# A change to a kernel

A Trainium2 kernel in raw Bass. Each change is traced through the code before it is run; then its result is given, and at the end why.

## The inputs

From the reference program:

~~~python
D_MODEL = 1024
BATCH = 1
SEQ = 512
DEPTH = 1
CTX_LEN = 256
GRID_W = 64
D_MIX = D_MODEL
D_ATTN = D_MIX // 2
D_CONV = D_MIX - D_ATTN
HEAD_DIM = 64
N_Q_HEADS = D_ATTN // HEAD_DIM
N_KV_HEADS = 2
GROUP = N_Q_HEADS // N_KV_HEADS
ROPE_AXIS_DIM = HEAD_DIM // 2
ROPE_THETA = 10000.0
Q_BLOCK = 128
CONV_WIDTH = 31
CONV_PAD = (CONV_WIDTH - 1) // 2
EPS = 1e-6
Q_LO, Q_HI = 0, D_ATTN
K_LO, K_HI = Q_HI, Q_HI + N_KV_HEADS * HEAD_DIM
V_LO, V_HI = K_HI, K_HI + N_KV_HEADS * HEAD_DIM
ZA_LO, ZA_HI = V_HI, V_HI + D_ATTN
GLU_LO, GLU_HI = ZA_HI, ZA_HI + 2 * D_CONV
ZC_LO, ZC_HI = GLU_HI, GLU_HI + D_CONV
D_IN = ZC_HI
N_MIXERS = 2
MIX_WIDTH = 3 * D_MODEL // 4
MEM_WIDTH = D_MODEL - MIX_WIDTH
MEM_HEADS = 4
MEM_HEAD_DIM = MEM_WIDTH // MEM_HEADS
MEM_TOKENS = 256
RWKV_HEADS = MIX_WIDTH // HEAD_DIM
DECAY_LORA = 64
ICLR_LORA = 64
GATE_LORA = 128
RWKV_COLS = 3 * MIX_WIDTH + DECAY_LORA + ICLR_LORA + GATE_LORA
RWKV_IN = RWKV_COLS + MEM_WIDTH
D_FF = 4 * D_MODEL
def setup_inputs(seed=0):
    out = dict(first_inputs(seed))
    for name, value in second_inputs(seed + 1).items():
        if name != "x":
            out[name + "_2"] = value
    return out
def setup_inputs(seed=0):
    import zlib
    import numpy as np
    out = dict(_drawn_inputs(seed))
    spreads = {}
    factors = {'ctx': 3.117,
     'b_mod': 2.964,
     'q_norm_w': 8.0,
     'k_norm_w': 8.0,
     'conv_b': 7.034,
     'conv_ln_w': 3.613,
     'conv_ln_b': 8.0,
     'b_pw': 5.864,
     'mem_norm_g_2': 8.0,
     'mem_q_norm_g_2': 8.0,
     'mem_k_norm_g_2': 8.0,
     'rw_w2_2': 4.837,
     'rw_a0_2': 3.578,
     'rw_k_k_2': 11.239,
     'rw_lnx_g_2': 11.696,
     'rw_lnx_b_2': 55.264,
     'norm_ffn_g_2': 3.637,
     'rw_r_k_2': 3.107}
    for name, (base, spread) in spreads.items():
        noise = np.random.default_rng([zlib.crc32(name.encode()), seed]).standard_normal(out[name].shape)
        drawn = base * np.exp(spread * noise) if base else spread * noise
        out[name] = jnp.asarray(drawn.astype(out[name].dtype))
    for name, factor in factors.items():
        out[name] = (out[name] * factor).astype(out[name].dtype)
    return out
~~~

## The kernel

This version passes the check below. Parts that the changes do not touch are left out, as marked.

~~~python
from contextlib import ExitStack
import numpy as np
import concourse.bass as bass
from concourse import mybir
F32 = mybir.dt.float32
F32R = mybir.dt.float32r
ALU = mybir.AluOpType
ACT = mybir.ActivationFunctionType
AX = mybir.AxisListType.X
P = 128
D = 1024
DK = D // P
S = 512
SC = 256
SM = 256
DH = 64
NQ = 4
CK = 4
TAPS = 31
PAD = (TAPS - 1) // 2
SKEYS = SC + S
# ... lines 22 to 34 left out
GRID_W = 64
EPS = 1e-6
GN_EPS = 64e-5
DECAY = float(np.exp(-0.5))
KK_LEAST = 1e-24
KK_SCALE = 2.0 ** 16
SIG_MOST = 1e18
RING = 6
SBUF_AT, SBUF_WORDS = 4160, 57344
LINE = 64
QT = S // P
STEPS = NQ * QT
MTILES = S // P
MUNITS = 2 * MTILES
MU_AMID, MU_BEHIND = {0: 0, 1: 2, 2: 3, 4: 5}, {0: 1, 3: 4}
MU_SOLVE = len(MU_AMID) + len(MU_BEHIND)
MU_CHAIN = MU_SOLVE + 1
MU_STEPS = (1, 2, 3, 4)
MIXED_AT = {2: [0], 3: [1, 2], 4: [3]}
ROTATE_7 = -1
TURN_LAG, VALUE_LAG = 2, 3
PROBS, TURNED = 2 * VALUE_LAG, 4
TURN_HALF = KT // 2
STEP_TAPS = [2, 3, 4, 5, 5, 5, 5, 6]
CONV_TILES = {12: 0, 13: 1, 14: 2, 15: 3}
# ... lines 60 to 77 stand in the diff
       ("conv_b", 4), ("ln_w", 4), ("ln_b", 4), ("b_pw", 4), ("conv_w", 4 * TAPS), ("mu", 20),
       ("w0", 6), ("a0", 6), ("k_k", 6), ("k_a", 6), ("r_k", 6), ("lnx_g", 6), ("lnx_b", 6),
       ("g_mix", 8), ("g_ffn", 8), ("g_mem", 8), ("mqn", 1), ("mkn", 1), ("cc", 16)]
AT = {}
_n = 0
for _k, _w in VEC:
    AT[_k] = _n
    _n += _w
NVEC = -(-_n // LINE) * LINE
LORA_AT, G2_AT = NVEC, NVEC + 768
NSMALL = NVEC + 2 * 768
MU_WDAD, MU_GD, MU_PAIR = 0, 1, 2
GROUP_COLS = 32
TAB = [("cos", S), ("sin", S), ("reset", S), ("rot", P), ("heads", P), ("ident", P),
       ("eye", C), ("before", C), ("upto", C), ("m1", C), ("m1t", C)] + [(f"m{b}", C) for b in LEVELS] + [("ones", P), ("pick", 4)]
TAT = {}
_n = 0
for _k, _w in TAB:
    TAT[_k] = (_n, _w)
    _n += _w
NTAB = _n
EARLY = ("a0", "g0", "a1", "g1")
EARLY_BEFORE = {"a0": 0, "g0": 1, "a1": 2, "g1": 3}
FILLER_BANK = 3
BEFORE_SUMS = 16
BEFORE_TURN = {0: 2, 1: 2}
BEHIND_TURN = 4
IN_BLOCKS = ([f"{x}{i}" for i in range(CK) for x in "ag"] + ["k", "v"] + [f"q{j}" for j in range(NQ)]
             + [f"zc{i}" for i in range(CK)] + [f"za{j}" for j in range(NQ)])
BLOCKS = ([n for k in range(DK)
           for n in [f"shift{k}", f"scale{k}"] + [x for x in EARLY if EARLY_BEFORE[x] == k]]
          + IN_BLOCKS[len(EARLY):] + [f"gate{k}" for k in range(DK)] + ["pw0", "pw1"]
# ... lines 110 to 118 left out
SPLIT = IN_BLOCKS + BLOCKS[BLOCK_AT["out0"]:]
# ... lines 120 to 141 left out
def beside_level(p, b):
    n = LEVELS.index(b)
    if p + 1 == NP:
        return {0: [f"gm_{p - 1}"], 1: [f"gv_{p - 1}"], 3: [f"gg_{p - 1}"]}.get(n, []), []
    ahead = {1: [f"v_{p + 1}"], 2: [f"gg_{p - 1}"] * (p > 0), 3: [f"gv_{p - 1}"] * (p > 0),
             4: [f"w_{p + 2}", f"A_{p + 2}"] * (p + 2 < NP)}.get(n, [])
    behind = {0: [f"gm_{p - 1}"] * (p > 0), 2: [f"mv_{p}"], 3: [f"bon_{p + 1}"], 4: [beside_chain(p, "k")]}.get(n, [])
    return ahead, behind
QZ_BLOCKS = [f"q{j}" for j in range(NQ)] + [f"zc{i}" for i in range(CK)] + [f"za{j}" for j in range(NQ)]
CTX_TILE = 5
def split_beside(n):
    if n < OWN_BUFFERS + 2:
        return {1: [OWN_BUFFERS], 2: [OWN_BUFFERS + 1], 5: [OWN_BUFFERS + 2], 6: [OWN_BUFFERS + 3]}.get(n, [])
    return [n + 2] * (n + 2 < len(IN_BLOCKS))
def psum_order():
    o = [("x_sum", 1, 2)]
    def modulated(k):
        if k < DK:
            o.append((f"m{k}", 1, 4 + k % 2))
    def modulated_turn(k):
        if k < DK:
            o.append((f"mt{k}", 1, 6 + k % 2))
# ... lines 164 to 166 left out
    def early(x):
        o.append((x, 1, EARLY.index(x)))
# ... lines 169 to 178 left out
    early("g1")
    modulated_turn(5)
    for k in range(4, DK):
        modulated(k + 2)
        modulated_turn(k + 2)
    for n, x in enumerate(IN_BLOCKS[len(EARLY):2 * CK]):
        o.append((x, 1, 4 + n))
        if n == 0:
            o.append(("ctx_sum", 1, 7))
    rotation = [None]
    def add(*names):
        o.extend((n, 1, rotation[0]) for n in names)
    add("kx", "kc", "hs0", "rot0", "hs1", "vx")
    for n, x in enumerate(QZ_BLOCKS):
        add(x)
        if n == 0:
            add("v_hi")
        elif n <= NQ:
            add(f"hs{1 + n}", f"rot{n}")
    o.append(("v_lo", 1, 7))
    for u in range(STEPS + VALUE_LAG):
        if u < STEPS:
            for h in range(2):
                o.append((f"s{u}_{h}", 2, 2 * h))
        t, v = u - TURN_LAG, u - VALUE_LAG
# ... lines 204 to 213 stand in the diff
    o.extend([("pw2", 1, 4), ("pw3", 1, 7)])
    add(*(f"out{m}" for m in range(5)), "mem_sum", *(f"out{m}" for m in range(5, DK)))
    add("kmem0", "h1_sum", "kmem1", "wdad", "hs6", "gd", "hs7")
    side = [0]
    def aside(*names):
        for n in names:
            o.append((n, 1, side_banks[0][side[0] % len(side_banks[0])]))
            side[0] += 1
    side_banks = [(4, 5)]
    def memory_unit(i):
        if i < MUNITS:
            aside(*(f"e{i}_{h}" for h in range(HEADS)))
        if 0 <= i - MAHEAD < MUNITS:
            aside(f"et{i - MAHEAD}")
        v = i - MAHEAD - 1
        if 0 <= v < MUNITS and v % MTILES == 0:
            o.append((f"mo{v // MTILES}", 1, 7))
    add(*(f"{x}_0" for x in "kwAr"), "vmem", "v_0", "kks_0", "bon_0", *(f"{x}_1" for x in "wAkr"), "kks_1")
    for p in range(NP):
        final = p == NP - 1
        if final:
            side_banks[0] = (4, 5, 4, 6, 5, 4, 6, 5, 4) + (6, 5, 4) * MUNITS
            side[0] = 0
        o.extend([(f"nf_{p}", 2, 0), (f"na_{p}", 2, 2), (f"ka_{p}", 2, 6)])
        o.extend((f"{x}_{p}", 1, n) for n, x in zip((0, 1, 4, 5), ("ta", "tb", "tk", "tv")))
# ... lines 239 to 257 left out
        o.append((f"gr_{p}", 2, 2))
        o.append((f"f_{p}", 2, 0))
        o.append((f"yu_{p}", 2, 4 if final else 6))
# ... lines 261 to 263 left out
        for n in CHAIN:
# ... lines 265 to 267 left out
            o.append((f"h_{p}_{n}", 1, n % 2))
            if n == CHAIN[1]:
                o.append((f"yh_{p}", 1, 2))
            if n == G and p == NP - 2:
                o.append(("hs8", 1, 3))
# ... lines 273 to 276 left out
    o.append(("mix0", 1, 5))
    for n, x in enumerate(("gm", "gv", "gg")):
        o.append((f"{x}_{NP - 1}", 1, n % 2))
    o.append(("mix1", 1, 4))
    for n in range(DK - PAIR_MIX):
        o.append((f"mix{PAIR_MIX + n}", 1, (0, 1, 2, 3, 6, 7)[n]))
# ... lines 283 to 295 left out
def psum_plan():
    last, fulls, frees, at, plan = [None] * 8, [0] * 8, [0] * 8, 0, {}
    for name, n, pinned in psum_order():
# ... lines 299 to 301 left out
        before = []
        for b in range(here, here + n):
            if last[b] is not None and last[b] not in before:
                before.append(last[b])
# ... lines 306 to 310 left out
def last_product(block):
# ... lines 312 to 315 left out
    return {"k": "kc", "v": "v_lo", "pw0": "pw1",
            "pw1": "pw3"}.get(block, block)
def build(nc, small, tables, xT, ctxT, memT, weights, saved, outT):
    plan = psum_plan()
    with ExitStack() as ctx:
# ... lines 321 to 343 left out
        HS = sb("head_squares", P, 2, S)
        HR = sb("head_rstd", P, 2, S)
# ... lines 346 to 351 left out
        SMALLT = sb("small_temps", P, 112 + 2 * STEPS, line=8)
# ... lines 353 to 365 left out
        CV = region(4 * S, CK, S)
        CTX = region(12 * S, DK, SC)
        PT = region(8 * S, TURNED, SKEYS)
        at = 16 * S
        GLU = region(at, CK, S + 2 * PAD); at += -(-CK * (S + 2 * PAD) // LINE) * LINE
        QD = region(at, NQ, S)
# ... lines 372 to 375 left out
        PR.append(region(at + NQ * S, SKEYS)); at += 2 * NQ * S
# ... lines 377 to 380 left out
        ZC = region(at, CK, S); at += CK * S
        MEM = region(at, DK, SM)
        ZA = region(at, NQ, S); at += NQ * S
        CTS = [region(at, S), region(14464 - S, S)]; at += S
        MODROW = T1
        CTXSQ = region(16 * S, DK, SC)
# ... lines 387 to 391 left out
        AR.append(region(at, 2, NC, C)); at += 2 * S
# ... lines 393 to 416 left out
        NORML = over("norm_squares_low", "head_squares", S, P, S)
        assert sums_at + 2 * S + P == 21632
        KKL = over("key_squares_low", "head_squares", 0, P, S)
# ... lines 420 to 425 left out
        QHI = over("queries_high", "work", 20608, P, NQ, S)
        QLO = over("queries_low", "work", 10368, P, NQ, S)
# ... lines 428 to 437 left out
        WH.append(over("out_weights_high", "work", 0, P, 2, D))
        WL.append(over("out_weights_low", "work", 16 * S, P, 2, D))
        WH.append(over("pair_weights_high", "ring", 2 * D, P, 2, D))
        WL.append(over("pair_weights_low", "ring", 4 * D, P, 2, D))
        WH.append(over("weights_high", "work", 2 * FH_TILES * S, P, 2, D))
        WL.append(over("weights_low", "work", 2 * FH_TILES * S + 2 * D, P, 2, D))
        OUTH = over("gated_high", "normed", 0, P, DK, S)
        low_at = {4: ("memory_keys_values", 0), 5: ("memory_keys_values", S), 6: ("work", 14 * S), 7: ("work", 15 * S)}
        low_at.update({k: ("work", 20608 + k * S) for k in range(NQ)})
# ... lines 447 to 458 left out
        def col(name, i=0, rows=slice(0, P)):
            return SV[rows, AT[name] + i:AT[name] + i + 1]
# ... lines 461 to 484 left out
        INVERSE = SMALLT[:, 112:112 + 2 * STEPS]
# ... lines 486 to 500 left out
        head_sq, head_rs = sem("head_squares_ready"), sem("head_rstd_ready")
# ... lines 502 to 536 left out
        def bank(name, w=None, rows=slice(0, P)):
            b, n = plan[name][:2]
            return psum[rows, b * S:b * S + (w or n * S)]
# ... lines 540 to 543 left out
        def is_free(name):
            return free[plan[name][0]], plan[name][3]
# ... lines 546 to 551 left out
        def split_used(q):
            name = SPLIT[q]
            if not name.startswith("down"):
                return is_full({"k": "kx", "v": "vx"}.get(name, name))
# ... lines 556 to 564 left out
        sigmoids = ([(f"g{i}", True, is_free(f"a{i}")) for i in range(CK)]
                    + [(f"zc{i}", False, is_free(f"zc{i}")) for i in range(CK)]
                    + [(f"za{j}", False, is_free(f"za{j}")) for j in range(NQ)]
                    + [(f"conv{i}", False, (conv_act, i + 1)) for i in range(CK)]
# ... lines 569 to 571 left out
        for n, (name, frees, _) in enumerate(sigmoids):
            kept += not frees
            sig_at[name] = (n, is_free(name) if frees else (sig_exp, kept))
        heads = ([("kx", (k_ready, 1)), ("kc", is_free("kc"))] + [(f"q{j}", (q_ready, j + 1)) for j in range(NQ)]
# ... lines 576 to 580 left out
        def _(sp):
# ... lines 582 to 587 left out
            for b, name in enumerate(BLOCKS):
# ... lines 589 to 593 left out
                if name == "out6":
                    sp.wait_ge(*is_free(f"pw{CK - 1}"))
                    sp.wait_ge(*is_free(f"o{NQ - 1}"))
# ... lines 597 to 638 left out
        def _(pe):
# ... lines 640 to 722 left out
            def modulated_turn(k):
                if k >= DK:
                    return
                filler(BEFORE_TURN.get(k, 0))
# ... lines 727 to 773 left out
            for x in IN_BLOCKS[len(EARLY):2 * CK]:
                in_product(x, x)
                if x == IN_BLOCKS[len(EARLY)]:
                    pe.wait_ge(ctx_summed, 1)
                    one("ctx_sum", tab("ones"), CTXSQ[:, 0, :], SC)
            in_product("k", "kx")
            pe.wait_ge(ctx_ready, 1)
            pe.wait_ge(token_tables_in, 16)
            project("k", "kc", lambda k: CTX[:, k, :], SC)
            head_sums(0)
            rotate(0, "kx")
            head_sums(1, SC)
            in_product("v", "vx")
            for n, x in enumerate(QZ_BLOCKS):
# ... lines 788 to 794 left out
                elif n <= NQ:
# ... lines 796 to 798 left out
            out = take("v_lo", SC)
            for t in range(SC // P):
# ... lines 801 to 809 left out
            def spread_inverse(j):
                out = take(f"spread{j}")
                pe.wait_ge(inverse_ready, QT * (j + 1))
                for qt in range(QT):
                    for h in range(2):
                        i = 2 * (QT * j + qt) + h
                        ins = pe.matmul(out[h * DH:(h + 1) * DH, qt * P:(qt + 1) * P],
                                        INVERSE[:, i:i + 1].to_broadcast([P, DH]), tab("ident"), start=True, stop=True)
                full_inc(ins, f"spread{j}")
            def pointwise(n):
                wt = loaded(f"pw{n // 2}")
                out = take(f"pw{n}")
                for k in range(CK):
                    pe.wait_ge(conv_act, k + 1)
                    at = (n % 2 * CK + k) * P
                    ins = pe.matmul(out, wt[:, at:at + P], CV[:, k, :], start=k == 0, stop=k == CK - 1)
                full_inc(ins, f"pw{n}")
            def beside_attention(i):
                name, lo, hi = BESIDE_ATTENTION.get(i, (None, 0, 0))
# ... lines 829 to 839 left out
                if name[:6] == "spread":
                    spread_inverse(int(name[6]))
# ... lines 842 to 848 left out
                for k in range(lo, hi):
                    pe.wait_ge(conv_out, CK if k == CK - 1 else CK - 1)
                    ins = pe.matmul(outs["beside"], tab("ones"), CV[:, k, :], start=k == 0, stop=k == CK - 1)
                if hi == CK:
                    full_inc(ins, name)
            pe.wait_ge(k_low, 1)
            pe.wait_ge(*is_free("v_hi"))
            def score_pair(u):
                j, qt = divmod(u, QT)
                pe.wait_ge(q_low, j + 1)
                s = [take(f"s{u}_{h}") for h in range(2)]
                for lo, hi in ((0, S), (S, SKEYS)):
                    for h in range(2):
                        rows = slice(h * DH, (h + 1) * DH)
                        at = slice(qt * P, (qt + 1) * P)
                        pe.matmul(s[h][:, lo:hi], QHI[rows, j, at], KH[rows, lo:hi], start=True, stop=False)
                        pe.matmul(s[h][:, lo:hi], QHI[rows, j, at], KL[rows, lo:hi], start=False, stop=False)
                        ins = pe.matmul(s[h][:, lo:hi], QLO[rows, j, at], KH[rows, lo:hi], start=False, stop=True)
                        if hi == SKEYS:
                            full_inc(ins, f"s{u}_{h}")
            def turn_probs(t, h):
                pe.wait_ge(*is_free(f"s{t}_{h}"))
                for x in range(2):
                    turn(f"pt{t}_{h}_{x}", TURN_HALF,
                         PR[(2 * t + h) % PROBS][:, x * TURN_HALF * P:(x + 1) * TURN_HALF * P])
            def value_pair(v, o):
                j, qt = divmod(v, QT)
                for x in range(2):
                    pe.wait_ge(*is_free(f"pt{v}_1_{x}"))
                for t in range(KT):
                    for h in range(2):
                        last = pe.matmul(o[h * DH:(h + 1) * DH, qt * P:(qt + 1) * P],
                                         VT[:, t, h * DH:(h + 1) * DH],
                                         PT[:, (2 * v + h) % TURNED, t * P:(t + 1) * P],
                                         start=t == 0, stop=t == KT - 1)
                        if qt == QT - 1 and t == KT - 1:
                            full_inc(last, f"o{j}")
            for u in range(STEPS + VALUE_LAG):
                if u < STEPS:
                    score_pair(u)
# ... lines 889 to 896 stand in the diff
                    if v % QT == 0:
                        o = take(f"o{v // QT}")
# ... lines 899 to 904 stand in the diff
            def gated_tile(n, k):
                pe.wait_ge(out_low, n + 1)
            for m in range(DK):
                if m == 5:
                    pe.wait_ge(mem_summed, 1)
                    one("mem_sum", tab("ones"), MEMSQ[:, 0, :], SM)
                full_inc(split_product(f"out{m}", take(f"out{m}"), lambda k: OUTH[:, k, :], lambda k: OUTL[k][:],
                                       order=OUT_ORDER, each=gated_tile if m == 0 else None), f"out{m}")
            def memory_keys(i, lo, hi):
                if lo == 0:
                    outs[i] = take(f"kmem{i}", SM)
                for k in range(lo, hi):
                    last = pe.matmul(outs[i], MEMW[:, i, k * P:(k + 1) * P], MEM[:, k, :], start=k == 0, stop=k == DK - 1)
                if hi == DK:
                    full_inc(last, f"kmem{i}")
            def memory_values(lo, hi):
                if lo == 0:
                    outs["vmem"] = take("vmem")
                for n in range(lo, hi):
                    t, k = divmod(n, DK)
                    last = pe.matmul(outs["vmem"][:, t * SM:(t + 1) * SM], MEM[:, k, t * P:(t + 1) * P],
                                     MEMW[:, 2 + k // 4, (k % 4) * SM:(k % 4 + 1) * SM],
                                     start=k == 0, stop=k == DK - 1)
                if hi == MT * DK:
                    full_inc(last, "vmem")
# ... lines 930 to 1136 left out
            for p in range(NP):
# ... lines 1138 to 1149 left out
                for b in LEVELS:
# ... lines 1151 to 1156 left out
                    if p == NP - 1:
# ... lines 1158 to 1163 left out
                        memory_unit(MU_AMID.get(LEVELS.index(b)))
# ... lines 1165 to 1181 left out
                    if p == NP - 1:
                        memory_unit(MU_BEHIND.get(LEVELS.index(b)))
# ... lines 1184 to 1286 left out
        def _(act):
# ... lines 1288 to 1297 left out
            def sigmoid(name, src, out=None, bias=0.0, scale=-1.0, rows=slice(0, P)):
                sigmoid_start(name, src, bias, scale, rows)
                sigmoid_end(name, out, rows)
            def sigmoid_start(name, src, bias=0.0, scale=-1.0, rows=slice(0, P)):
                n, exp_done = sig_at[name]
                if n >= 2 and sigmoids[n - 2][2] is not None:
                    act.wait_ge(*sigmoids[n - 2][2])
                act.activation(SG[rows, n % 2, :], src, ACT.Exp, bias=bias, scale=scale).then_inc(exp_done[0], 1)
            def sigmoid_end(name, out=None, rows=slice(0, P)):
                n, _ = sig_at[name]
                e = SG[rows, n % 2, :]
                act.wait_ge(sig_den, n + 1)
                link(act.activation(e, e, ACT.Ln))
                act.activation(e if out is None else out, e, ACT.Exp, scale=-1.0).then_inc(sig_out, 1)
            def head_norm(name, w=S, weight=None, rot_before=None):
                head_squares(name, w, weight, rot_before)
                head_rstd(name, w)
            def head_squares(name, w=S, weight=None, rot_before=None):
                n = head_at[name]
                act.wait_ge(*is_full(name))
                act.activation(HS[:, n % 2, 0:w], bank(name, w), ACT.Square).then_inc(head_sq, 1)
                if weight is not None:
                    if rot_before is not None:
                        act.wait_ge(*is_free(rot_before))
                    free_inc(act.activation(QW[:, 0:w], bank(name, w), ACT.Copy, scale=weight), name)
            def head_rstd(name, w=S):
                n = head_at[name]
                if n >= 2:
                    act.wait_ge(*heads[n - 2][1])
                rms(f"hs{n}", HR[:, n % 2, 0:w], w, 1.0 / DH, EPS, head_rs)
# ... lines 1328 to 1365 left out
                act.wait_ge(x_scaled, k + 1)
                act.activation(UH[:, k, :], U[:, k, :], ACT.Identity, bias=MOD[:, 0, k, 0:1]).then_inc(u_high, 1)
            modulated_rows(0)
            weights_high(0)
            modulated_high(0)
            modulated_rows(1)
            for k in range(DK):
                if k < len(EARLY) - 1:
                    weights_high(k + 1)
                modulated_high(k + 1)
                modulated_rows(k + 2)
                if k == CTX_TILE:
                    act.wait_ge(ctx_in, 16)
                    act.activation(CTXSQ, CTX, ACT.Square).then_inc(squares, 1)
            weights_high(4)
            weights_high(5)
            def first_taps(i):
                act.wait_ge(*is_free(f"a{i}"))
                w = [col("conv_w", i * TAPS + t) for t in range(OWN_TAPS)]
                act.activation(CV[:, i, :], GLU[:, i, 0:S], ACT.Identity, bias=col("conv_b", i), scale=w[0])
                if i > 1:
                    act.wait_ge(conv_out, i - 1)
                act.activation(CTS[i % 2], GLU[:, i, 1:1 + S], ACT.Copy, scale=w[1]).then_inc(conv_begun, 1)
            for n, x in enumerate(IN_BLOCKS):
                for q in split_beside(n):
# ... lines 1391 to 1397 stand in the diff
                    first_taps(FIRST_TAPS.index(n))
                if x == "g2":
                    for k in range(DK):
                        act.wait_ge(ctx_scaled, k + 1)
# ... lines 1402 to 1409 stand in the diff
                if x == "q0":
                    copy_out("v_hi", flat[:, SC:SKEYS], S)
                if x[0] == "q":
                    if x == "q0":
                        act.wait_ge(consts_ready, 1)
                    head_squares(x, weight=QN8, rot_before=f"rot{x[1]}")
                if n > SPLIT_AT["q0"] and n <= SPLIT_AT["q0"] + NQ:
                    head_rstd(IN_BLOCKS[n - 1])
                if x == "q1":
                    act.wait_ge(*is_free("kc"))
                    act.activation(KH[:], KTT, ACT.Copy).then_inc(k_high, 1)
                if SPLIT_AT["q0"] + 1 < n <= SPLIT_AT["q0"] + 1 + NQ:
                    j = n - SPLIT_AT["q0"] - 2
                    act.wait_ge(q_ready, j + 1)
                    act.activation(QHI[:, j, :], QD[:, j, :], ACT.Copy).then_inc(q_high, 1)
                if x[0] == "z":
                    act.wait_ge(*is_full(x))
                    sigmoid(x, bank(x))
            def exp_scores(i, out, name, w):
                free_inc(act.activation(out, bank(name, w), ACT.Exp,
                                        bias=NEGMAX[:, i % 4:i % 4 + 1],
                                        accum_out=ROWSUM[:, i % 4:i % 4 + 1]), name)
            def exp_pair(u, h):
                i = 2 * u + h
                act.wait_ge(negmax, i + 1)
                if i >= PROBS:
                    before = i - PROBS
                    act.wait_ge(*is_full(f"pt{before // 2}_{before % 2}_1"))
                exp_scores(i, PR[i % PROBS], f"s{u}_{h}", SKEYS)
            def turned_out(t, h):
                for x in range(2):
                    copy_out(f"pt{t}_{h}_{x}", PT[:, (2 * t + h) % TURNED, x * TURN_HALF * P:(x + 1) * TURN_HALF * P],
                             TURN_HALF * P)
            copy_out("v_lo", flat[:, 0:SC], SC)
            act.wait_ge(q_low, NQ)
            for u in range(STEPS + TURN_LAG):
                t = u - TURN_LAG
                if t >= 0:
                    turned_out(t, 0)
                if u < STEPS:
                    for h in range(2):
                        exp_pair(u, h)
                if 0 <= t < VECTOR_TURNS:
                    turned_out(t, 1)
                if u == 2:
                    copy_out("gate_m", MODROW)
                if u == 9:
                    act.wait_ge(*is_free("cmean"))
                    act.activation(SQ[:, 0:CK, :], CV, ACT.Square).then_inc(conv_sq, 1)
                if u in CONV_SIGMOIDS:
                    n = CONV_SIGMOIDS[u]
                    act.wait_ge(conv_ln, n + 1)
                    sigmoid(f"conv{n}", CV[:, n, :])
                if u in (SPLIT_OUT, SPLIT_OUT + 1):
                    weights_high(SPLIT_AT["out0"] + u - SPLIT_OUT)
                if u == 11:
                    rms("cvar", RS[:, 1, :], S, 1.0 / (CK * P), EPS, conv_rs)
            act.wait_ge(*is_full(f"pt{STEPS - 1}_1_1"))
            for k in OUT_ORDER:
                if k < NQ - 1:
                    act.wait_ge(*is_free(f"spread{k}"))
                act.wait_ge(*is_free(f"o{k}" if k < NQ else f"pw{k - NQ}"))
# ... lines 1472 to 1486 left out
            for k in range(DK):
                act.wait_ge(normed, 1 + k)
                act.activation(UHX[:, k, :], U[:, k, :], ACT.Copy).then_inc(u_high, 1)
                if k == 3:
                    head_squares("kmem0", SM)
            head_squares("kmem1", SM)
# ... lines 1493 to 1499 left out
            sigmoid("wd", T1[0:DH, :], scale=-2.0, rows=slice(0, DH))
            shift_start("gd", MU_GD, T2)
            act.wait_ge(*is_free("gd"))
            sigmoid("gd_sig", T2, out=SGD)
            for i in range(2):
                head_rstd(f"kmem{i}", SM)
            def memory_unit(i):
                if i is None:
                    return
                if i < MUNITS:
                    if i > MAHEAD:
                        act.wait_ge(*is_full(f"et{i - MAHEAD - 1}"))
                    for h in range(HEADS):
                        act.wait_ge(negmax, 2 * STEPS + 2 * i + h + 1)
# ... lines 1514 to 1519 left out
            def pair_start(p):
                for i, x in enumerate("wA"):
                    act.wait_ge(*is_full(f"{x}_{p}"))
                    act.wait_ge(sig_out, sig_at[f"{x}_{p}"][0] - 1)
                    sigmoid_start(f"{x}_{p}", bank(f"{x}_{p}"), bias=NEG[:, i * NP + p:i * NP + p + 1])
            def pair_inputs(p):
# ... lines 1526 to 1528 left out
                for x, out in (("w", EL), ("A", AV)):
                    sigmoid_end(f"{x}_{p}", out)
# ... lines 1531 to 1540 left out
                if p < 2:
                    act.activation(HS[:, 0, :], K0, ACT.Square, scale=col("k_k", p)).then_inc(kk_sq, 1)
                else:
                    link(act.activation(HS[:, 0, :], K0, ACT.Square, scale=col("k_k", p)))
# ... lines 1545 to 1590 left out
            for p in range(NP):
# ... lines 1592 to 1599 left out
                for b in LEVELS:
# ... lines 1601 to 1609 left out
                    if p == NP - 1:
                        memory_unit(MU_AMID.get(LEVELS.index(b)))
# ... lines 1612 to 1623 left out
                        memory_unit(MU_BEHIND.get(LEVELS.index(b)))
# ... lines 1625 to 1640 left out
                if p == NP - 2:
                    head_norm("qm0")
                    head_norm("qm1")
# ... lines 1644 to 1654 left out
            for q in range(SPLIT_AT["mix0"], len(SPLIT)):
                name = SPLIT[q - 1]
                if name.startswith("mix"):
# ... lines 1658 to 1660 left out
                    act.activation(UH[:, m, :], X[:, m, :], ACT.Copy, scale=col("g_ffn", m)).then_inc(u_high, 1)
# ... lines 1662 to 1673 left out
        def _(vec):
# ... lines 1675 to 1704 left out
            link(vec.tensor_scalar(QN8, col("qn"), DH ** -0.5, None, ALU.mult))
            link(vec.tensor_scalar(MQN8, col("mqn"), DH ** -0.5, None, ALU.mult))
# ... lines 1707 to 1731 left out
            def modulated_columns(k):
# ... lines 1733 to 1737 left out
                link(scaled_product(MOD[:, 1, k, :], MOD[:, 1, k, :], 1.0, col("norm_w", k).to_broadcast([P, 2]), ALU.add))
            def context_scaled(lo, hi):
                vec.wait_ge(rstd, 2)
                for k in range(lo, hi):
                    scaled_product(CTX[:, k, :], CTX[:, k, :], MOD[:, 1, k, 1:2], RS[:, 1, 0:SC]).then_inc(ctx_scaled, 1)
# ... lines 1743 to 1751 left out
                if 2 <= k < len(EARLY):
                    weights_low(k)
            weights_low(4)
            vec.wait_ge(squares, DK // 2 + 1)
            for half in (4, 2, 1):
                ins = vec.tensor_tensor(CTXSQ[:, 0:half, :], CTXSQ[:, 0:half, :], CTXSQ[:, half:2 * half, :], ALU.add)
                if half > 1:
                    link(ins)
            ins.then_inc(ctx_summed, 1)
            weights_low(5)
            vec.wait_ge(zeroed, 2)
            def glu(i):
                s = sigmoid_of(f"g{i}")
                vec.wait_ge(*is_full(f"a{i}"))
                free_inc(vec.tensor_tensor(GLU[:, i, PAD:PAD + S], bank(f"a{i}"), s, ALU.mult), f"a{i}")
            def convolve(i, lo, hi):
                sums = (CV[:, i, :], CTS[i % 2])
                if lo == OWN_TAPS:
                    vec.wait_ge(conv_begun, i + 1)
                for t in range(lo, hi):
                    if t >= OWN_TAPS + 2:
                        vec.wait_ge(vec_step, steps[0] - 1)
                    scaled_sum(sums[t % 2], GLU[:, i, t:t + S], col("conv_w", i * TAPS + t), sums[t % 2]).then_inc(vec_step, 1)
                    steps[0] += 1
# ... lines 1776 to 1792 stand in the diff
                    i, t = at // LATER_TAPS, at % LATER_TAPS + OWN_TAPS
                    n = min(TAPS - t, more)
                    convolve(i, t, t + n)
                    at += n
                    more -= n
                return at
            taps = 0
            for n, x in enumerate(IN_BLOCKS):
                behind = split_beside(n) if n == OWN_BUFFERS else []
                for q in split_beside(n):
                    if q not in behind:
                        weights_low(q)
                more = IN_TAPS[n]
                if x[0] in "gz":
                    denominator(x)
                    if taps:
                        more -= AMID_TAPS
                        taps = convolve_on(taps, AMID_TAPS)
                if x[0] == "g":
                    glu(int(x[1]))
# ... lines 1813 to 1824 stand in the diff
                if SPLIT_AT["q0"] + 2 < n <= SPLIT_AT["q0"] + 2 + NQ:
                    j = n - SPLIT_AT["q0"] - 3
                    vec.wait_ge(q_high, j + 1)
                    vec.tensor_tensor(QLO[:, j, :], QD[:, j, :], QHI[:, j, :].bitcast(F32), ALU.subtract).then_inc(q_low, 1)
                if x[0] == "z":
                    s = sigmoid_of(x)
                    out = ZC if x[1] == "c" else ZA
                    free_inc(vec.tensor_tensor(out[:, int(x[2]), :], bank(x), s, ALU.mult), x)
                if x in ("a2", "g2"):
                    half = "ag".index(x[0]) * DK // 2
                    context_scaled(half, half + DK // 2)
                taps = convolve_on(taps, more)
                for q in behind:
                    weights_low(q)
            def row_max(i, name, w):
                vec.wait_ge(*is_full(name))
                one = slice(i % 4, i % 4 + 1)
                vec.tensor_reduce(NEGMAX[:, one], bank(name, w), AX, ALU.max, negate=True).then_inc(negmax, 1)
            def divide(i):
                at = 2 * i % 4
                for h in range(HEADS):
                    vec.wait_ge(*is_free(f"e{i}_{h}"))
                link(vec.reciprocal(ROWINV[:, at:at + 2], ROWSUM[:, at:at + 2]))
                for h in range(HEADS):
                    probs = MPR[i % (MAHEAD + 1)][:, h * SM:(h + 1) * SM]
                    ins = vec.tensor_scalar(probs, probs, ROWINV[:, at + h:at + h + 1], None, ALU.mult)
                ins.then_inc(probs_scaled, 1)
            def invert_pair(u):
                for h in range(2):
                    vec.wait_ge(*is_free(f"s{u}_{h}"))
                i = 2 * u % 4
                vec.reciprocal(INVERSE[:, 2 * u:2 * u + 2], ROWSUM[:, i:i + 2]).then_inc(inverse_ready, 1)
            def times_inverse_sums(j, x):
                vec.wait_ge(*is_full(f"spread{j}"))
                ins = vec.tensor_tensor(x, bank(f"spread{j}"), x, ALU.mult)
                free_inc(ins, f"spread{j}")
                return ins
            def gated_heads(j):
# ... lines 1863 to 1869 stand in the diff
            def gated_conv(n):
                vec.wait_ge(*is_full(f"pw{n}"))
                free_inc(scaled_product(CAT[:, NQ + n, :], bank(f"pw{n}"), col("b_pw", n), ZC[:, n, :], ALU.add),
                         f"pw{n}")
            vec.wait_ge(*is_free("za3"))
            for u in range(STEPS + VALUE_LAG):
                if u >= QT + VALUE_LAG and (u - VALUE_LAG) % QT == 0:
                    gated_heads((u - VALUE_LAG) // QT - 1)
                if u > PW_FROM:
                    gated_conv(u - PW_FROM - 1)
                if u < STEPS:
                    for h in range(2):
                        row_max(2 * u + h, f"s{u}_{h}", SKEYS)
                if u == 9:
                    vec.wait_ge(*is_full("cmean"))
                    for n in range(CK):
                        ins = scaled_sum(CV[:, n, :], bank("cmean"), -1.0 / (CK * P), CV[:, n, :])
# ... lines 1887 to 1892 stand in the diff
                    vec.tensor_tensor(SQ[:, 0, :], SQ[:, 0, :], SQ[:, 1, :], ALU.add).then_inc(squares_added, 1)
                if u - 1 in SPREAD_AT:
                    j = SPREAD_AT[u - 1]
                    vec.wait_ge(*is_free(f"o{j}"))
                    times_inverse_sums(j, CAT[:, j, :])
                if u < len(STEP_TAPS):
                    taps = convolve_on(taps, STEP_TAPS[u])
                if u == 4:
                    modulation_columns("gate", 2, "b_gate")
                if u - 1 in CONV_SIGMOIDS:
                    n = CONV_SIGMOIDS[u - 1]
                    e = sigmoid_of(f"conv{n}")
                    vec.tensor_tensor(CV[:, n, :], CV[:, n, :], e, ALU.mult).then_inc(conv_act, 1)
                if u in CONV_TILES:
                    n = CONV_TILES[u]
                    vec.wait_ge(conv_rs, 1)
                    link(scaled_product(CV[:, n, :], CV[:, n, :], col("ln_w", n), RS[:, 1, :]))
# ... lines 1910 to 1916 stand in the diff
            def gated_low(n):
                k = OUT_ORDER[n]
                vec.wait_ge(out_high, n + 1)
                vec.tensor_tensor(OUTL[k][:], CAT[:, k, :], OUTH[:, k, :].bitcast(F32), ALU.subtract).then_inc(out_low, 1)
            times_inverse_sums(NQ - 1, ZA[:, NQ - 1, :])
            gated_low(0)
            vec.wait_ge(*is_free(f"spread{NQ - 1}"))
            gated_heads(NQ - 1)
            for n in range(1, 4):
                gated_low(n)
            gated_conv(1)
            for n in range(4, 6):
                gated_low(n)
            for n in range(2, CK):
                gated_conv(n)
                gated_low(NQ + n)
            vec.wait_ge(*is_free("gate_t"))
            for m in range(DK):
                if m + 2 < DK:
                    weights_low(SPLIT_AT["out0"] + m + 2)
                vec.wait_ge(*is_full(f"out{m}"))
                free_inc(scaled_sum(X[:, m, :], bank(f"out{m}"), MOD[:, 2, m, 0:1], X[:, m, :]), f"out{m}")
                if m > 1:
                    add_squares(SQ1, m - 1, (res_squares, m))
                if m == 2:
# ... lines 1942 to 1945 left out
                if m == 5:
                    vec.wait_ge(rstd, 3)
                    for k in range(DK):
                        ins = scaled_product(MEM[:, k, :], MEM[:, k, :], col("g_mem", k), HR[:, 0, 0:SM])
                    ins.then_inc(mem_normed, 1)
            add_squares(SQ1, DK - 1, (res_squares, DK))
            def normalise(n, row, gain, behind=None):
                vec.wait_ge(rstd, n)
                for k in range(DK + 1):
                    if k < DK:
                        scaled_product(U[:, k, :], X[:, k, :], col(gain, k), RS[:, row, :]).then_inc(normed, 1)
# ... lines 1957 to 1961 left out
            def shift_end(name, n, m, out):
                vec.wait_ge(partial, n)
                return scaled_sum(out[:, 1:S], bank(name)[:, 0:S - 1], col("mu", m), out[:, 1:S])
# ... lines 1965 to 1974 left out
            for i in range(2):
                vec.wait_ge(head_rs, 7 + i)
                free_inc(scaled_product(KMEM[:, i, :], bank(f"kmem{i}", SM), col("mkn"), HR[:, i, 0:SM]), f"kmem{i}")
            def memory_queries(i):
                vec.wait_ge(head_rs, 9 + i)
# ... lines 1980 to 2007 left out
            def changed_key(p):
                vec.wait_ge(sig_out, sig_at[f"A_{p}"][0] + 1)
                link(vec.tensor_scalar(QW[:], AV, col("k_a", p), KA1[:, p:p + 1], ALU.mult, ALU.add))
# ... lines 2011 to 2013 left out
                scaled_product(T2, R0, col("r_k", p), QW[:]).then_inc(bonus_in, 1)
# ... lines 2015 to 2035 left out
            def unit_key(p):
                vec.wait_ge(kk_rs, p + 1)
                scaled_product(KKN, K0, col("k_k", p), HR[:, 0, :]).then_inc(key_step, 1)
# ... lines 2039 to 2065 left out
            def gn_finish(p):
                o = CAT[:, p, :]
                vec.wait_ge(gn_rs, p + 1)
                link(scaled_product(o, o, col("lnx_g", p), HR[:, 1, :]))
                scaled_sum(o, o, col("lnx_b", p), BV[p % len(BV)], ALU.add).then_inc(gn_done, 1)
# ... lines 2071 to 2104 left out
            for p in range(NP):
                vec.wait_ge(*is_full(f"nf_{p}"))
                vec.tensor_tensor(NT, flipped(f"nf_{p}")[:, :, 0], mask("before", HEADS, G), ALU.mult)
# ... lines 2108 to 2118 left out
                for b in LEVELS:
# ... lines 2120 to 2130 left out
                        vec.tensor_tensor(MAK, by_head(f"ka_{p}")[:, :, :, 0], mask("before", HEADS, G), ALU.mult)
                        free_inc(vec.tensor_tensor(MRK, by_head(f"ka_{p}")[:, :, :, 1], mask("upto", HEADS, G),
                                                   ALU.mult), f"ka_{p}")
                    if p == NP - 1:
                        memory_unit(MU_AMID.get(LEVELS.index(b)))
# ... lines 2136 to 2171 left out
                    if p == NP - 1:
                        memory_unit(MU_BEHIND.get(LEVELS.index(b)))
# ... lines 2174 to 2243 left out
            for q in range(SPLIT_AT["mix0"], len(SPLIT) + 1):
                name = SPLIT[q - 1]
                if name.startswith("mix"):
# ... lines 2247 to 2252 left out
                    vec.scalar_tensor_tensor(out=UL[:, m, :], in0=X[:, m, :], scalar=col("g_ffn", m),
# ... lines 2254 to 2310 left out
def kernel(**inputs):
# ... lines 2312 to 2317 left out
    DA = NQ * P
    K_AT, V_AT, ZA_AT = DA, DA + P, DA + 2 * P
    A_AT = ZA_AT + DA
    G_AT, ZC_AT = A_AT + CK * P, A_AT + 2 * CK * P
    MW = NP * P
    def pair(j):
        return np.concatenate([np.arange(j * DH, (j + 1) * DH), np.arange((NQ + j) * DH, (NQ + j + 1) * DH)])
    out_rows = np.concatenate([pair(j) for j in range(NQ)] + [np.arange(DA, D)])
# ... lines 2326 to 2387 left out
    vec = {
        "norm_w": columns(a["norm_w"][0]), "b_shift": columns(b_mod[0:D]), "b_scale": columns(b_mod[D:2 * D]),
        "b_gate": columns(b_mod[2 * D:]), "qn": columns(two([a["q_norm_w"][0]] * 2)),
        "kn": columns(two([a["k_norm_w"][0]] * 2)), "conv_b": columns(a["conv_b"][0]),
        "ln_w": columns(a["conv_ln_w"][0]), "ln_b": columns(a["conv_ln_b"][0]), "b_pw": columns(a["b_pw"][0]),
        "conv_w": conv_w.T.reshape(CK, P, TAPS).transpose(1, 0, 2).reshape(P, -1),
# ... lines 2394 to 2415 left out
~~~

## The check

Each version is built for the chip and then run in the instruction-level simulator with its race detector on. The run must end, and the outputs must be finite and agree with the reference within bounds. A version can fail by a data race, a semaphore race, a deadlock, NaN or inf, wrong values, a read of memory that it has not written, or a refusal by the build. The simulator fills memory that was never written with NaN and refuses most reads of bytes that still belong to an earlier tile. The race detector takes semaphore waits and drains, with what follows from them, as order. Queue order serves between TensorE's matmuls and transposes, except in the row-tile case below; on another engine it does not order a compute instruction's write after an earlier compute instruction's read, whatever the distance. It also counts as data races, when nothing orders them, two engines on one PSUM bank and 32-partition quadrant, reads included; two matmuls from different row tiles of one tiling mode into one bank and quadrant; and two Pool instructions in which different Q7 cores both read or both write the same 16 partitions, the cores being counted from each operand's start partition. A wait on an engine's compute instruction covers its earlier compute instructions. Most reads of SBUF or PSUM bytes last written under another tensor's name are refused, padding included.

## Change 1, to the kernel above

~~~diff
--- before.py
+++ after.py
@@ -60,18 +60,20 @@
 CONV_SIGMOIDS = {12: 0, 13: 1, 14: 2, 16: 3}
 PW_FROM = 17
 VECTOR_TURNS = 13
+TURN_BANKS = {(VECTOR_TURNS, 1): (7, 5), (14, 1): (0, 1), (15, 1): (0, 1)}
 MAHEAD = 2
 OWN_TAPS = 2
 FIRST_TAPS = [2, 4, 11, 17]
 LATER_TAPS = TAPS - OWN_TAPS
-IN_TAPS = [0, 0, 2, 3, 3, 2, 3, 2] + [8, 9, 6, 4, 4, 4, 3] + [4] * 5 + [5, 3]
+IN_TAPS = [0, 0, 2, 3, 3, 2, 3, 2] + [8, 9, 6, 4, 4, 4, 4] + [4] * 5 + [4, 3]
 assert CK * LATER_TAPS == sum(IN_TAPS) + sum(STEP_TAPS)
 AMID_TAPS = 2
 BESIDE_ATTENTION = {n: ("gate_m", 4 * n, 4 * n + 4) for n in range(DK // 4)}
 BESIDE_ATTENTION.update({3: ("gate_t", 0, DK), 11: ("cvar", 0, CK)})
 BESIDE_ATTENTION.update({5 + k: ("cmean", k, k + 1) for k in range(CK)})
 BESIDE_ATTENTION.update({PW_FROM + n: (f"pw{n}", 0, CK) for n in range(2)})
-SPREAD_AT = {9: 0, 12: 1, 14: 2}
+SPREAD_AT = {10: 0, 12: 1, 14: 2}
+SPREAD_LAST = STEPS
 assert not set(SPREAD_AT) & set(BESIDE_ATTENTION)
 BESIDE_ATTENTION.update({u: (f"spread{j}", 0, CK) for u, j in SPREAD_AT.items()})
 VEC = [("norm_w", 8), ("b_shift", 8), ("b_scale", 8), ("b_gate", 8), ("qn", 1), ("kn", 1),
@@ -204,10 +206,10 @@
         for h in range(2):
             if 0 <= t < STEPS:
                 for x in range(2):
-                    o.append((f"pt{t}_{h}_{x}", 1, 4 + x))
+                    o.append((f"pt{t}_{h}_{x}", 1, TURN_BANKS.get((t, h), (4, 5))[x]))
             if h == 0 and v >= 0 and v % QT == 0:
                 o.append((f"o{v // QT}", 1, 6))
-        if u == STEPS + VALUE_LAG - 1:
+        if u == SPREAD_LAST:
             o.append((f"spread{NQ - 1}", 1, 2))
         if u in BESIDE_ATTENTION and BESIDE_ATTENTION[u][1] == 0:
             o.append((BESIDE_ATTENTION[u][0], 1, 5 if BESIDE_ATTENTION[u][0] == "pw1" else 7))
@@ -889,8 +891,6 @@
                 t, v = u - TURN_LAG, u - VALUE_LAG
                 if 0 <= t < STEPS:
                     turn_probs(t, 0)
-                if u == STEPS + VALUE_LAG - 1:
-                    spread_inverse(NQ - 1)
                 if v >= 0:
                     if v == 0:
                         pe.wait_ge(*is_free("v_lo"))
@@ -899,6 +899,8 @@
                     value_pair(v, o)
                 if 0 <= t < STEPS:
                     turn_probs(t, 1)
+                if u == SPREAD_LAST:
+                    spread_inverse(NQ - 1)
                 beside_attention(u)
             pointwise(2)
             pointwise(3)
@@ -1391,7 +1393,10 @@
                     weights_high(q)
                 if x[0] == "g":
                     act.wait_ge(*is_full(x))
-                    sigmoid(x, bank(x))
+                    sigmoid_start(x, bank(x))
+                    if x == f"g{CK - 1}":
+                        head_squares("kx", weight=col("kn"))
+                    sigmoid_end(x)
                 if x == "g0":
                     rms("ctx_sum", RS[:, 1, 0:SC], SC, 1.0 / D, EPS, rstd)
                 if n in FIRST_TAPS:
@@ -1402,8 +1407,9 @@
                         ins = act.activation(CTX[:, k, :], CTX[:, k, :], ACT.Identity, bias=MOD[:, 0, k, 1:2])
                     ins.then_inc(ctx_ready, 1)
                 if x == "k":
-                    head_norm("kx", weight=col("kn"))
-                    head_norm("kc", SC)
+                    head_squares("kc", SC)
+                    head_rstd("kx")
+                    head_rstd("kc", SC)
                 if x == "v":
                     copy_out("vx", RS[:, 0, :])
                     flat = VT.rearrange("p a b -> p (a b)")
@@ -1776,17 +1782,18 @@
                 if hi == TAPS:
                     vec.wait_ge(vec_step, steps[0])
                     vec.tensor_tensor(CV[:, i, :], CV[:, i, :], CTS[i % 2], ALU.add).then_inc(conv_out, 1)
-            def rotary(n, rs):
+            def rotary(n):
                 link(vec.tensor_tensor(T1, QW[:], tab("cos"), ALU.mult))
                 vec.wait_ge(*is_full(f"rot{n}"))
                 free_inc(vec.tensor_tensor(T2, bank(f"rot{n}"), tab("sin"), ALU.mult), f"rot{n}")
                 vec.wait_ge(*is_free(f"rot{n}"))
                 link(vec.tensor_tensor(T1, T1, T2, ALU.add))
-                vec.wait_ge(head_rs, rs + 1)
-            def queries(j):
+            def queries_turned(j):
                 vec.wait_ge(*((q_ready, j) if j else (k_ready, 1)))
                 vec.wait_ge(*is_free(f"q{j}"))
-                rotary(1 + j, 2 + j)
+                rotary(1 + j)
+            def queries_scaled(j):
+                vec.wait_ge(head_rs, 3 + j)
                 vec.tensor_tensor(QD[:, j, :], T1, HR[:, j % 2, :], ALU.mult).then_inc(q_ready, 1)
             def convolve_on(at, more):
                 while more:
@@ -1813,12 +1820,16 @@
                 if x == "k":
                     vec.wait_ge(token_tables_in, 16)
                     vec.wait_ge(*is_free("kx"))
-                    rotary(0, 0)
+                    rotary(0)
+                    vec.wait_ge(head_rs, 1)
                     vec.tensor_tensor(KTT[:, SC:SKEYS], T1, HR[:, 0, :], ALU.mult).then_inc(k_ready, 1)
                     vec.wait_ge(head_rs, 2)
                     free_inc(scaled_product(KTT[:, 0:SC], bank("kc", SC), col("kn"), HR[:, 1, 0:SC]), "kc")
                 if n > SPLIT_AT["q0"] and n <= SPLIT_AT["q0"] + NQ:
-                    queries(int(IN_BLOCKS[n - 1][1]))
+                    queries_turned(int(IN_BLOCKS[n - 1][1]))
+                    taps = convolve_on(taps, AMID_TAPS)
+                    more -= AMID_TAPS
+                    queries_scaled(int(IN_BLOCKS[n - 1][1]))
                 if x == "q2":
                     vec.wait_ge(k_high, 1)
                     vec.tensor_tensor(KL[:], KTT, KH[:].bitcast(F32), ALU.subtract).then_inc(k_low, 1)
@@ -1863,7 +1874,7 @@
                 vec.wait_ge(*is_full(f"o{j}"))
                 free_inc(vec.tensor_tensor(CAT[:, j, :], bank(f"o{j}"), ZA[:, j, :], ALU.mult), f"o{j}")
             def turned_out(t, h):
-                for x in range(2):
+                for x in (1, 0):
                     vec.wait_ge(*is_full(f"pt{t}_{h}_{x}"))
                     free_inc(vec.tensor_copy(PT[:, (2 * t + h) % TURNED, x * TURN_HALF * P:(x + 1) * TURN_HALF * P],
                                              bank(f"pt{t}_{h}_{x}", TURN_HALF * P)), f"pt{t}_{h}_{x}")
@@ -1887,6 +1898,8 @@
                     free_inc(ins, "cmean")
                 if 1 <= u <= STEPS:
                     invert_pair(u - 1)
+                if u == VECTOR_TURNS + TURN_LAG:
+                    turned_out(VECTOR_TURNS, 1)
                 if u == 10:
                     vec.wait_ge(conv_sq, 1)
                     link(vec.tensor_tensor(SQ[:, 0:2, :], SQ[:, 0:2, :], SQ[:, 2:CK, :], ALU.add))
@@ -1910,7 +1923,7 @@
                     vec.tensor_scalar(CV[:, n, :], CV[:, n, :], col("ln_b", n), None, ALU.add).then_inc(conv_ln, 1)
                 if u in CONV_SIGMOIDS:
                     denominator(f"conv{CONV_SIGMOIDS[u]}")
-                if VECTOR_TURNS <= u - TURN_LAG < STEPS:
+                if VECTOR_TURNS < u - TURN_LAG < STEPS:
                     turned_out(u - TURN_LAG, 1)
                 if u in (SPLIT_OUT, SPLIT_OUT + 1):
                     weights_low(SPLIT_AT["out0"] + u - SPLIT_OUT)
~~~

### Trace

1. The diff, in order.
 - Constants: `TURN_BANKS` added; `IN_TAPS` moves one tap from index 20 to 14; `SPREAD_AT` moves spread0 from 9 to 10; `SPREAD_LAST = STEPS`, so 16.
 - `psum_order`: pt13_1 goes to banks 7 and 5, pt14_1 and pt15_1 to banks 0 and 1, and spread3 (bank 2) moves to u = 16.
 - TensorE: `spread_inverse(3)` moves from u = 18 to after `turn_probs(t, 1)` at u = 16.
 - ScalarE: g sigmoids are split into start and end, with `head_squares("kx")` between them for g3; kc squares come before the kx rstd.
 - VectorE: `rotary` loses its `head_rs` wait, and queries are split into turned and scaled parts around two taps.
 - VectorE: `turned_out` runs x = 1 before x = 0.
 - VectorE: `turned_out(13, 1)` moves up to just after `invert_pair`; the late call serves t = 14 and 15.

2. Tap counts. `IN_BLOCKS` has 8+2+4+4+4 = 22 entries, and zc0 is index 14. Indices 0 to 7 sum to 15. The running totals are then 23, 32, 38, 42, 46, 50, 54, 58, 62, 66, 70, 74, 78, 81. `STEP_TAPS` sums to 35, and 81+35 = 116 = 4*29, so the assert holds. Could `more` go negative at zc0, which takes `AMID_TAPS` twice? It is 4-2-2 = 0, and `while more` ends. Tile 1 finishes at 58, in n = 15. ScalarE's `first_taps(3)` at n = 17 waits `conv_out` 2, so that wait is met.

3. Head norms. At g3, ScalarE now waits full(kx) between `sigmoid_start` and `sigmoid_end`. Could that close a cycle? TensorE issues kx right after g3. It needs block k's split weights and a free bank.
 - `split_beside` handles q = 8 in an earlier block on both engines: with `OWN_BUFFERS` = 6, as the explicit `weights_low(4)` and `weights_low(5)` calls suggest, it is n = 5.
 - The early a/g banks were released by glu(0), glu(1) and their exps; the unpinned bank choice is in left-out lines.
 - VectorE's denominator(g3) needs only the exp, which precedes the kx wait.
 No printed line makes kx depend on g3's sigmoid end.

4. kc squares before kx rstd: TensorE's order is kx, kc, hs0, rot0, hs1. kc needs `ctx_ready`, incremented by ScalarE at g2. The squares use `HS[:, 0]` and `HS[:, 1]`, so they do not collide. `head_rs` still counts kx as 1 and kc as 2.

5. Queries. The old wait was rs+1 = (2+j)+1 = 3+j, and `queries_scaled` waits 3+j. `HR[:, j % 2]` matches head index 2+j. T1 comes from a linked add before the taps, and the next `queries_turned` waits `(q_ready, j)`, which covers the read of T1. The taps write `CV` and `CTS`; whether `CTS` shares bytes with T1 lies in left-out lines. Nothing printed shows an overlap.

6. Spread0 at u = 10. It needs `inverse_ready` 4, reached when VectorE runs `invert_pair(3)` at u = 4. It takes bank 7, after cmean. cmean is taken at u = 5 and completed at u = 8 (k = 3), and VectorE frees it at u = 9. TensorE takes spread0 at u = 10. VectorE uses spread0 at u = 11, when u-1 = 10. The cvar product at u = 11 takes bank 7 after that use, and no VectorE step before the use waits on cvar. This place closes.

7. Banks in the tail, from `psum_order`:
 - u = 14: pt12_0 and pt12_1 on 4 and 5, then spread2 on 7 (`5 if ... == "pw1" else 7`).
 - u = 15: s15 on 0 to 3, pt13_0 on 4 and 5, o3 on 6 (v = 12), then pt13_1_0 on 7 and pt13_1_1 on 5.
 - u = 16: pt14_0 on 4 and 5, pt14_1 on 0 and 1, spread3 on 2.
 - u = 17: pt15_0 on 4 and 5, pt15_1 on 0 and 1, pw0 on 7.
 - u = 18: pw1 on 5.
 The last user of bank 7 before pt13_1_0 is therefore spread2.

8. Who releases spread2? Only `free_inc(ins, f"spread{j}")` inside `times_inverse_sums`. VectorE calls it under `if u - 1 in SPREAD_AT`; since `SPREAD_AT` has 14: 2, that is u = 15. Now VectorE's u = 15 in program order:
 - (15-3)%4 = 0, so `gated_heads(2)` runs; o2 was completed at u = 14.
 - row_max of s15_0 and s15_1.
 - `invert_pair(14)`.
 - `if u == VECTOR_TURNS + TURN_LAG`: 13+2 = 15, so `turned_out(13, 1)`.
 - Only later, `times_inverse_sums(2, CAT[:, 2, :])`, which would free spread2.

9. Can `turned_out(13, 1)` get past its waits? With `for x in (1, 0)` it first waits full(pt13_1_1), then full(pt13_1_0). TensorE produces both in `turn_probs(13, 1)`, where x = 0 comes first. Its target on bank 7 may be written only after spread2 is free. `turn` itself is left out, but every printed product obtains its bank through `take`, and the plan records the bank's previous user. So TensorE stops at pt13_1_0 until spread2 is freed, and pt13_1_1 behind it is never issued. VectorE waits for that product with the release of spread2 still ahead of it in its own stream.

10. Could another engine break the cycle? ScalarE takes `turned_out(t, 1)` only for t < 13 and never frees spread2. `gated_heads` frees an o bank, not a spread bank. VectorE runs its stream in order; the Trainium skill's PSUM page describes that queue as strict FIFO, so the later multiply cannot pass the blocked wait. Before the change, pt13_1 used banks 4 and 5 and its copy-out came after the spread2 multiply. The moved call and the move to bank 7 close this loop together.

11. Remaining places. pt14_1 on banks 0 and 1 follows the exp of s15_0, and spread3 on bank 2 follows the exp of s15_1. Spread3 needs `inverse_ready` 16, given by `invert_pair(15)` at VectorE's u = 16, before any t = 14 copy-out. These add no cycle of their own. If `take` did not wait, pt13_1_0 would overwrite spread2 instead, but the printed plan and the `is_free` waits argue against that.

12. The forecast is a hang at u = 15. TensorE waits for spread2's bank 7, VectorE waits for pt13_1_1 behind it, and ScalarE then stops for lack of products. Engine timing does not matter, since every edge is program order or a required semaphore value. No earlier fault showed in the norm, query or tap changes.

Verdict before the run: it deadlocks (chance of passing: 4 in 100).

### Result

The version deadlocked.

~~~text
DeadlockException: Deadlock detected!
simulate(): machine quiescent with 24 timeline(s) still parked — deadlock:
  core 0 I-11049: parked on SemWait { wait: SyncWait { sync_type: semaphore, id: 105, ant_name: Some("psum_full5"), wait_mode: sem_ge_imm, wait_value: Some(48), wait_reg: None }, receive_overhead_ns: 7 }
  core 0 I-212: parked on SemWait { wait: SyncWait { sync_type: semaphore, id: 105, ant_name: Some("psum_full5"), wait_mode: sem_ge_imm, wait_value: Some(51), wait_reg: None }, receive_overhead_ns: 0 }
  core 0 I-2139: parked on SemWait { wait: SyncWait { sync_type: semaphore, id: 115, ant_name: Some("psum_free7"), wait_mode: sem_ge_imm, wait_value: Some(17), wait_reg: None }, receive_overhead_ns: 29 }
[cut]
~~~

## Trying a fix

Steps 7 to 9 found it: `psum_free7` at 17 is TensorE's take for pt13_1_0, and `psum_full5` at 48 is VectorE's wait for pt13_1_1. The wait for 51 is likely pw1's, three bank-5 products later; the message is cut. The spread2 multiply must precede the copy-out.

~~~diff
--- before.py
+++ after.py
@@ -1899,6 +1899,4 @@
                 if 1 <= u <= STEPS:
                     invert_pair(u - 1)
-                if u == VECTOR_TURNS + TURN_LAG:
-                    turned_out(VECTOR_TURNS, 1)
                 if u == 10:
                     vec.wait_ge(conv_sq, 1)
@@ -1909,4 +1907,6 @@
                     vec.wait_ge(*is_free(f"o{j}"))
                     times_inverse_sums(j, CAT[:, j, :])
+                if u == VECTOR_TURNS + TURN_LAG:
+                    turned_out(VECTOR_TURNS, 1)
                 if u < len(STEP_TAPS):
                     taps = convolve_on(taps, STEP_TAPS[u])
~~~

At u = 15 VectorE now multiplies by spread2, which TensorE completes at u = 14, and frees bank 7 before it waits for pt13_1_1. TensorE can then issue both products. The later copy-outs use banks 0 and 1, released for pt14_1 by ScalarE's exponential and for pt15_1 by VectorE's earlier copy-out of pt14_1. No count or allocation moves. The remaining risk is a race hidden by the hang. Chance of passing: 86 in 100.

The patched version failed with a data race.

~~~text
RaceCondition: Single-core race (core 0)
READ(work_65) without proper synchronization with prior op WRITE(work_65) which is Activation instruction #239, but this READ is only synchronized with Activation instructions through #238.
Prior Instruction I-9341 : ACT Activation wait:S[psum_full4]>=49 out=[dt.float32@work_65_set+5632:[[22656, 128], [1, 384]]] in=[dt.float32@psum_set+2048:[[4096, 128], [1, 384]], 0, 1, 0] func=ActivationFunctionType.Copy  update:S[psum_free4]++1
Current Instruction I-2232 :  PE Matmult wait:S[psum_free1]>=7 out=[dt.float32@psum_set+3456:[[4096, 64], [1, 128]]] in=[dt.float32@work_65_set+5632:[[22656, 128], [1, 128]], dt.float32@work_65_set+15232:[[22656, 128], [1, 64]]] start_tensor_calc=True stop_tensor_calc=False tile_size=(128, 64) tile_position=(0, 0) 
~~~

### A second try, on top of the first

The first fault is gone; the hang hid this one. Instruction #239 (I-9341) is ScalarE's copy from bank 4 (psum+2048) into work+5632, which is `PT[:, 2]` (4096 + 2 * 768): pt15_0_0. I-2232 is the first matmul of `value_pair(15)`: its output 3456 is bank 6, quarter 3. It waits only for pt15_1_x, here `psum_free1` at 7. Before the change both halves used banks 4 and 5, so taking pt15_1_x already waited for pt15_0_x. `(15, 1): (0, 1)` in `TURN_BANKS` removed that order. Values 13 and 14 keep it, because `turn_probs(v + 1, 0)` retakes banks 4 and 5 first; 15 has no successor. `value_pair` must wait for both heads' copies itself, which keeps the new banks.

~~~diff
--- before.py
+++ after.py
@@ -877,5 +877,6 @@
                 j, qt = divmod(v, QT)
                 for x in range(2):
-                    pe.wait_ge(*is_free(f"pt{v}_1_{x}"))
+                    for h in range(2):
+                        pe.wait_ge(*is_free(f"pt{v}_{h}_{x}"))
                 for t in range(KT):
                     for h in range(2):
~~~

Each value product now follows all four copies. ScalarE's `turned_out(15, 0)` waits only for products already issued, so no cycle arises. For earlier steps the added waits are already met, and later increments on those banks follow the counted ones, so no semaphore race is expected. PT reuse remains covered by the full waits. The remaining risk is a later fault in the tail or in left-out lines that this race hid. Chance of passing: 88 in 100.

The patched version passed the check.

The run confirms that the tail of the turned products now completes in order in the simulator; the patched version was not run on a chip. The patch cures the race. For values before 15 the added waits repeat order that already held, so no overlap is lost there. The first try gives up part of the move: pt13_1's copy-out now follows the spread2 multiply. The first try's reading of the wait for 51 rests on left-out lines. The printed lines show no other place to mend.

## Why change 1 failed

A copy-out must not stand ahead of the release of the bank that its own product needs, when one in-order engine makes both. That follows from `take` on TensorE and program order on VectorE. Before the change `pt13_1` used banks 4 and 5, and its copy-out came after the multiply.

The second rule is that a read must be ordered after every write of its bytes that another engine made, by its own wait or by one that implies it. A wait on one head's copy serves for the other's only where the waited copy is the later one on the same engine, or where something else orders the other copy before the read, such as a take of the bank that the copy frees.

A chip would hang too in the first case: no engine can satisfy either wait, and the Trainium skill's page on debugging hangs lists unsatisfiable semaphore waits as a cause.

The trace in hindsight. The forecast was right, by the true cause. Steps 8 and 9 decided it, and they hold. The result settles the doubt in step 11 whether `take` waits, since a wait on `psum_free7` is parked. Step 9 rested on the left-out `turn` and `take`, step 3 on an inferred `OWN_BUFFERS`, and step 5 left the bytes of `CTS` open.

Step 11 stopped at cycles and missed the lost order between ScalarE's copy of `pt15_0` and `value_pair(15, o)`. The hang hid it from the first run.

To carry over. When a copy-out is moved up and its product moved to another bank, check that the bank's previous user is released earlier in the same engine's stream. Check too which waits the old shared bank had implied.
